# A change to a kernel

A Trainium2 kernel in Tile. Each change is traced through the code before it is run; then its result is given, and at the end why.

## The inputs

From the reference program:

~~~python
D_MODEL = 2048
BATCH = 1
SEQ = 256
DEPTH = 1
N_HEADS_A = 16
HEAD_DIM_A = 128
Q_RANK = 512
KV_RANK = 256
N_HEADS_IDX = 16
HEAD_DIM_IDX = 64
TOP_K_MAX = 256
Q_BLOCK = 128
N_BUCKETS = 32
MAX_DISTANCE = 128
SSM_EXPAND = 2
D_INNER = SSM_EXPAND * D_MODEL
SSM_HEAD_DIM = 64
N_HEADS_B = D_INNER // SSM_HEAD_DIM
SSM_GROUPS = 8
D_STATE = 128
CONV_WIDTH = 4
CHUNK = 128
D_XBC = D_INNER + 2 * SSM_GROUPS * D_STATE
D_FF = ((8 * D_MODEL // 3 + 255) // 256) * 256
IN_SPLITS = (Q_RANK, KV_RANK, HEAD_DIM_IDX, N_HEADS_IDX, D_INNER, D_XBC, N_HEADS_B, D_MODEL, D_MODEL)
D_IN_PROJ = sum(IN_SPLITS)
EPS = 1e-6
kernel_name = "hybrid_dsa_ssd_gated_block"
~~~

The reference program's inputs, by name, type and shape:

~~~text
x: float32 [1, 256, 2048]
c: float32 [1, 2048]
w_ada: float32 [1, 2048, 12288]
b_ada: float32 [1, 12288]
norm1_g: float32 [1, 2048]
w_in: float32 [1, 2048, 15248]
cq_norm_g: float32 [1, 512]
ckv_norm_g: float32 [1, 256]
kidx_norm_g: float32 [1, 64]
kidx_norm_b: float32 [1, 64]
w_uq: float32 [1, 512, 2048]
w_iq: float32 [1, 512, 1024]
w_uk: float32 [1, 256, 2048]
w_uv: float32 [1, 256, 2048]
rel_bias: float32 [32, 16]
conv_w: float32 [1, 4, 6144]
conv_b: float32 [1, 6144]
dt_bias: float32 [1, 64]
a_log: float32 [1, 64]
d_skip: float32 [1, 64]
ssm_norm_g: float32 [1, 4096]
w_proj_a: float32 [1, 2048, 2048]
w_proj_b: float32 [1, 4096, 2048]
w_out: float32 [1, 2048, 2048]
norm2_g: float32 [1, 2048]
w_gate: float32 [1, 2048, 5632]
w_up: float32 [1, 2048, 5632]
w_down: float32 [1, 5632, 2048]
final_g: float32 [2048]
~~~

## The kernel

This version passes the check below. Parts that the changes do not touch are left out, as marked.

~~~python
from collections import deque
from contextlib import ExitStack
import concourse.bass as bass
import concourse.tile as tile
from concourse import mybir
from concourse._compat import with_exitstack
from concourse.masks import make_identity
F32 = mybir.dt.float32
F32R = mybir.dt.float32r
AF = mybir.ActivationFunctionType
ALU = mybir.AluOpType
PSUM = bass.MemoryType.PSUM
DRAM = bass.MemoryType.DRAM
P = 128
NACC = 4
NRES = 8
ZLEAD = 9
NWARM = 14
NCYC = 3
AHEAD = 2
BG = (4, 8, 8, 24, 4)
SSD_LAG = 3
OUTC = ((0, 1), (1, 2), (2, 4), (12, 14), (4, 6), (6, 8), (14, 16), (8, 10), (10, 12))
OUTP = 12
PARTS = (2, 3, 4, 4, 3)
NS = 40
L = 256
D = 2048
KT = D // P
NH = 16
FF = 5632
FT = FF // P
LEAD1 = 2048 // (2048 // (256 * PARTS[0]) * 128)
SEEDED = (1, 2)
EPS = 1e-6
NEG = -1e30
LOW = -2e38
GONE = -3e38
C_C, C_N1, C_BADA, C_CQ, C_CKV, C_CW, C_CB, C_SSM, C_N2, C_FIN = 0, 16, 32, 128, 132, 134, 326, 374, 406, 422
NCOLS = 438
@with_exitstack
def hybrid_block_kernel(
    ctx: ExitStack,
    tc: tile.TileContext,
    x,
    cols,
    rows,
    dskip,
    relb,
    onehot,
    ada1,
    ada2,
    w_s,
    w_z,
    w_iq,
    w_att,
    w_pa,
    w_ssm,
    w_pb,
    w_out,
    w_gu,
    w_dn,
    out,
):
    nc = tc.nc
    act, dve, pool, pe = nc.scalar, nc.vector, nc.gpsimd, nc.tensor
    def open_pool(stack, name, bufs=1, space=None, side=None):
        kw = {} if space is None else {"space": space}
        if side:
            kw["side"] = side
        if name in ("pa1", "pa2", "pb1", "pb2", "pc", "pf", "psa", "pss", "pa"):
            kw["reuse_waits"] = "tile"
        return stack.enter_context(tc.tile_pool(name=name, bufs=bufs, **kw))
    cst = open_pool(ctx, "cst")
    wp = open_pool(ctx, "wp", 3)
    hp = open_pool(ctx, "hp")
    tmp = open_pool(ctx, "tmp", 2)
    stl, str_ = ExitStack(), ExitStack()
    ctx.callback(stl.close)
    ctx.callback(str_.close)
    pcy = open_pool(stl, "pcy", 1, PSUM, "left")
    cyc = [pcy.tile([P, 2, L], F32, name=f"cyc{i}") for i in range(NCYC)]
    pres = open_pool(str_, "pres", 1, PSUM, "right")
    res = [pres.tile([P, 2, L], F32, name=f"res{i}") for i in range(NRES // 2)]
    banks = {"side": open_pool(stl, "pss0", 1, PSUM, "left")}
    def open_side():
        str_.close()
        banks["side"] = open_pool(str_, "pss", 8 - NACC, PSUM, "right")
    def open_acc():
        stl.close()
        banks["acc"] = open_pool(stl, "psa", NACC, PSUM, "left")
# ... lines 92 to 95 left out
    def ps_side(name):
        return banks["side"].tile([P, 512], F32, tag="ps", name=name)
# ... lines 98 to 103 left out
    def load_to(n):
        while state["loaded"] < min(n, len(entries)):
            e = state["loaded"]
            if e < LEAD1:
                raw = part[:, 8 * e + 8 : 8 * e + 16].rearrange("p a b -> p (a b)")
            elif e < state["nx"] and e % 6 == 3:
                raw = px.tile([P, 2048], F32, tag="rawx", name=f"raw{e}")
            elif e < state["nl"] and e % 6 == 4:
                raw = part[:, 0:8].rearrange("p a b -> p (a b)")
            elif e < state["nl"] and e % 6 == 5:
                raw = rawy
            else:
                raw = wp.tile([P, 2048], F32, tag="raw", name=f"raw{e}")
            src = entries[e][0]
            nc.sync.dma_start(raw[:, : src.shape[1]], src)
            raws[e] = raw
            state["loaded"] += 1
    def process_to(n):
        while state["done"] <= n:
            e = state["done"]
            load_to(max(LEAD1 + 4, e + (6 if e + 6 < state["nl"] else 4 if e + 4 < state["nx"] else 3)))
            entries[e][1](raws.pop(e))
            state["done"] += 1
    def advance():
        for _ in range(len(gens)):
            g = gens.popleft()
            try:
                next(g)
                gens.append(g)
            except StopIteration:
                pass
# ... lines 135 to 139 left out
    def drain():
        while gens or serial:
            advance()
    class Job:
        def __init__(self, src, fn, pre=None, ticks=1, tk=False, piece=2048):
            self.piece = piece
            self.fn, self.pre, self.ticks, self.tk = fn, pre, ticks, tk
            self.first = False
            self.entry = len(entries)
            entries.append((src, self.split))
        def split(self, raw):
            self.wh = wp.tile([P, 16, P], F32R, tag="wh", name=f"wh{self.entry}")
            self.wl = wp.tile([P, 16, P], F32R, tag="wl", name=f"wl{self.entry}")
            whf = self.wh.rearrange("p a b -> p (a b)")
            wlf = self.wl.rearrange("p a b -> p (a b)")
            n = self.piece
            for c in range(0, 2048, n):
                o = slice(c, c + n)
                act.activation(whf[:, o], raw[:, o], AF.Copy)
                dve.tensor_tensor(wlf[:, o], raw[:, o], whf[:, o].bitcast(F32), op=ALU.subtract)
    jobs = []
    def flush():
        while deferred:
            deferred.popleft()[1]()
    def run_jobs():
        for i, job in enumerate(jobs):
            flush()
            if job.first and job.pre:
                job.pre()
            process_to(jobs[min(i + AHEAD, len(jobs) - 1)].entry)
            if job.pre and not job.first:
                job.pre()
            state["job"] = i
            job.fn(job.wh, job.wl)
            while deferred and deferred[0][0] < i:
                deferred.popleft()[1]()
            for _ in range(1 if job.tk else job.ticks):
                advance()
    def mm3(acc, wh, wl, rhs, first, last):
        if acc.shape[1] > L:
            pe.matmul(acc, wh, rhs, start=first, stop=last)
            pe.matmul(acc[:, :L], wl, rhs[:, :L], start=False, stop=last, skip_group_check=True)
            return
        pe.matmul(acc, wh, rhs[:, :L], start=first, stop=False)
        pe.matmul(acc, wh, rhs[:, L:], start=False, stop=False)
        pe.matmul(acc, wl, rhs[:, :L], start=False, stop=last)
    accs = {}
    def product_jobs(key, srcs, order, rhs, post, pre=None, ticks=1, pref=None, wide=False, narrow=()):
        count, seen = {}, {}
        for m, _ in order:
            count[m] = count.get(m, 0) + 1
        def body(part):
            def fn(wh, wl):
                for t, (m, k) in enumerate(part):
                    n = seen.get(m, 0)
                    if n == 0:
                        if pref:
                            pref(m)
                        while deferred and len(deferred) + len(accs) >= NACC:
                            deferred.popleft()[1]()
                        accs[key, m] = banks["acc"].tile([P, 512], F32, tag="acc", name=f"acc_{key}_{m}")
                        if not wide or m in narrow:
                            accs[key, m] = accs[key, m][:, :L]
                    acc = accs[key, m]
                    mm3(acc, wh[:, t], wl[:, t], rhs(k), n == 0, n == count[m] - 1)
                    if t < 15 and (t + 1) * ticks // 16 > t * ticks // 16:
                        advance()
                    seen[m] = n + 1
                    if n == count[m] - 1:
                        del accs[key, m]
                        deferred.append((state["job"], lambda m=m, acc=acc: post(m, acc)))
            return fn
        for g, src in enumerate(srcs):
            jobs.append(Job(src, body(order[16 * g : 16 * g + 16]), pre if g == 0 else None, ticks, True))
    def evac(acc, dst):
        lo = tmp.tile([P, L], F32, tag="ev", name="ev", bufs=3)
        act.activation(lo, acc[:, L:], AF.Copy)
        dve.tensor_tensor(dst, acc[:, :L], lo, op=ALU.add)
    def split_act(val, hl):
        act.activation(hl[:, :L], val, AF.Copy)
        dve.tensor_tensor(hl[:, L:], val, hl[:, :L].bitcast(F32), op=ALU.subtract)
    cc = cst.tile([P, NCOLS], F32, name="cc")
    nc.sync.dma_start(cc, cols)
    rw = mxp.tile([P, L], F32, name="rw")
    dsk = mxp.tile([P, 32], F32, name="dsk")
    dskw = mxp.tile([P, 64], F32, name="dskw")
    ident = cst.tile([P, P], F32, name="ident")
    make_identity(nc, ident)
    ones = cst.tile([P, P], F32, name="ones")
    pool.memset(ones, 1.0)
    tri = mxp.tile([P, P], F32, name="tri")
    pool.affine_select(tri, ones, [[1, P]], ALU.is_ge, 0.0, base=0, channel_multiplier=-1)
    rb = cst.tile([32, 16], F32, name="rb")
    eps = cst.tile([P, 1], F32, name="eps")
    pool.memset(eps, EPS)
    cact = cst.tile([P, 16], F32, name="cact")
    a1 = cst.tile([P, 16], F32, name="a1")
    s1 = cst.tile([P, 16], F32, name="s1")
    mods = cst.tile([P, 4, 16], F32, name="mods")
    a2 = cst.tile([P, 16], F32, name="a2")
    dt = mxp.tile([P, 2, 64], F32, name="dt")
    acs = mxp.tile([P, 2, 64], F32, name="acs")
    dend = mxp.tile([P, 64], F32, name="dend")
    ctmp = cst.tile([P, 16], F32, name="ctmp")
    act.activation(ctmp, cc[:, C_C : C_C + 16], AF.Tanh, scale=0.5)
    dve.tensor_scalar(cact, cc[:, C_C : C_C + 16], 0.5, None, op0=ALU.mult)
    dve.scalar_tensor_tensor(cact, ctmp, 1.0, cact, op0=ALU.add, op1=ALU.mult)
    dve.tensor_scalar(cc[:, C_CW : C_CB + 48], cc[:, C_CW : C_CB + 48], 0.5, None, op0=ALU.mult)
    d_z = dr.tile([32, P, L], F32, name="d_z")
    d_sa = dr.tile([16, P, L], F32, name="d_sa")
    d_x1 = dr.tile([16, P, L], F32, name="d_x1")
    d_sga = dr.tile([16, P, L], F32, name="d_sga")
    d_sgb = dr.tile([16, P, L], F32, name="d_sgb")
    d_acs = dr.tile([64, L], F32, name="d_acs")
    d_rb = dr.tile([16, 384], F32, name="d_rb")
    d_tz = dr.tile([16, P, 384], F32, name="d_tz")
    def inv_rms(dst, ps, n):
        act.activation(dst, ps, AF.Sqrt, bias=eps[: dst.shape[0]], scale=1.0 / n)
        dve.reciprocal(dst, dst)
    def rms_cols(sums, n, name):
        ps = ps_side(name)
        for i, s in enumerate(sums):
            for c in range(2):
                pe.matmul(
                    ps[:, c : c + 1], s[:, c * P : c * P + P], ones[:, 0:1],
                    start=(i == 0 and c == 0), stop=(i == len(sums) - 1), skip_group_check=True,
                )
        r = tmp.tile([P, 2], F32, tag="rcol", name="rcol")
        inv_rms(r, ps[:, 0:2], n)
        return r
    def rms_all(r, name):
        ps = ps_side(name + "b")
        for c in range(2):
            pe.matmul(
                ps[:, c * P : c * P + P], r[:, c : c + 1].to_broadcast([P, P]), ident, start=True, stop=True
            )
        return ps[:, :L]
    def rms_rows(sums, n, name):
        return rms_all(rms_cols(sums, n, name), name)
    h = hp.tile([P, KT, 512], F32R, tag="h", name="h")
    A = {}
    sta, sts, st0 = ExitStack(), ExitStack(), ExitStack()
    psc = open_pool(sta, "psc", side="right")
    A["sc"] = psc.tile([P, 384], F32, name="sc")
    stw = ExitStack()
    rawy = open_pool(stw, "py", side="right").tile([P, 2048], F32, name="rawy")
    def open_pa():
        stw.close()
        pa = open_pool(sta, "pa", side="right")
        A["kv"] = pa.tile([P, 2, 512], F32R, name="kvs")
        A["cq"] = pa.tile([P, 4, 512], F32R, name="cqs")
    pS = open_pool(sts, "ps_part")
    part = pS.tile([P, NS, L], F32, name="part")
    stx = ExitStack()
    px = open_pool(stx, "px")
    p0 = open_pool(st0, "p0")
    xs0 = p0.tile([P, KT, L], F32, name="xs0")
    xr = bgp.tile([P, 1024], F32, tag="acc2", name="xr")[:, :L]
    def load_x():
        for q in range(4):
            nc.sync.dma_start(xs0[:, 4 * q : 4 * q + 4], x[4 * q : 4 * q + 4].rearrange("k p t -> p k t"))
    def norm1():
        ps = ps_side("n1")[:, :L]
        for k in range(KT):
            sq = tmp.tile([P, L], F32, tag="zv" if k % 2 else "zt", name="sq")
            act.activation(sq, xs0[:, k], AF.Square)
            pe.matmul(ps, ones, sq, start=(k == 0), stop=(k == KT - 1))
        inv_rms(xr, ps, D)
    def warm():
        ps = cyc[0]
        for _ in range(NWARM):
            pe.matmul(ps.rearrange("p a (b c) -> p (a b) c", b=2), ones, ones[:, None, :].to_broadcast([P, 4, P]), start=True, stop=True)
    def ada1_entries(k0, n):
        w = 256 * n
        per = 2048 // w
        off = 16 * P * 256 * k0
        res = []
        def fn_for(a, b):
            def fn(raw):
                if a == 0:
                    state["acc"] = p0.tile([P, 256 * max(PARTS)], F32, tag="aacc", name=f"aacc{k0}", bufs=2)
                acc = state["acc"][:, :w]
                hw = w // 2 if b == KT else w
                for c in range(0, w, hw):
                    for k in range(a, b):
                        o = w * (k - a) + c
                        r, v = raw[:, o : o + hw], acc[:, c : c + hw]
                        if k == 0:
                            dve.tensor_scalar(v, r, cact[:, 0:1], None, op0=ALU.mult)
                        else:
                            dve.scalar_tensor_tensor(v, r, cact[:, k : k + 1], v, op0=ALU.mult, op1=ALU.add)
                if b == KT:
                    with tc.high_priority(400):
                        finish(acc)
            return fn
        def finish(acc):
            ps = ps_side(f"ada{k0}")
            for b in range(2 * n):
                pe.matmul(ps[:, b : b + 1], acc[:, b * P : b * P + P], ones[:, 0:1], start=True, stop=True)
            sl = slice(k0, k0 + n)
            dve.tensor_tensor(s1[:, sl], ps[:, 0:n], cc[:, C_BADA + k0 : C_BADA + k0 + n], op=ALU.add)
            dve.tensor_tensor(a1[:, sl], ps[:, n : 2 * n], cc[:, C_BADA + 16 + k0 : C_BADA + 16 + k0 + n], op=ALU.add)
            dve.scalar_tensor_tensor(
                a1[:, sl], a1[:, sl], 1.0, cc[:, C_N1 + k0 : C_N1 + k0 + n], op0=ALU.add, op1=ALU.mult
            )
            for k in range(k0, k0 + n):
                x_, a_, s_ = xs0[:, k], a1[:, k : k + 1], s1[:, k : k + 1]
                dve.scalar_tensor_tensor(x_, x_, a_, xr, op0=ALU.mult, op1=ALU.mult)
                act.activation(h[:, k, :L], x_, AF.Identity, bias=s_)
                dve.scalar_tensor_tensor(h[:, k, L:], x_, s_, h[:, k, :L].bitcast(F32), op0=ALU.add, op1=ALU.subtract)
            if k0 + n == KT:
                st0.close()
                open_a1()
        for a in range(0, KT, per):
            b = min(a + per, KT)
            src = ada1[off + P * w * a : off + P * w * b].rearrange("(p f) -> p f", p=P)
            res.append((src, fn_for(a, b)))
        return res
    def ada2_entry(v, half, g):
        def fn(raw):
            if g == 0:
                state["acc2"] = bgp.tile([P, 1024], F32, tag="acc2", name=f"acc2_{v}_{half}")
            a = state["acc2"]
            for j in range(2):
                k = 2 * g + j
                r = raw[:, 1024 * j : 1024 * j + 1024]
                if k == 0:
                    dve.tensor_scalar(a, r, cact[:, 0:1], None, op0=ALU.mult)
                else:
                    dve.scalar_tensor_tensor(a, r, cact[:, k : k + 1], a, op0=ALU.mult, op1=ALU.add)
            if g == 7:
                ps = ps_side(f"ada2_{v}_{half}")
                for b in range(8):
                    pe.matmul(ps[:, b : b + 1], a[:, b * P : b * P + P], ones[:, 0:1], start=True, stop=True)
                o = C_BADA + 16 * (v + 2) + 8 * half
                s = slice(8 * half, 8 * half + 8)
                dve.tensor_tensor(mods[:, v, s], ps[:, 0:8], cc[:, o : o + 8], op=ALU.add)
                if v == 2:
                    o = C_N2 + 8 * half
                    dve.scalar_tensor_tensor(a2[:, s], mods[:, 2, s], 1.0, cc[:, o : o + 8], op0=ALU.add, op1=ALU.mult)
                if v in (0, 3):
                    dve.tensor_scalar(mods[:, v, s], mods[:, v, s], 0.5, None, op0=ALU.mult)
        entries.append((ada2[16 * v + 8 * half + g], fn))
    bg = deque()
    def add_bg(n=1):
        for _ in range(n):
            if bg:
                ada2_entry(*bg.popleft())
    hr = lambda k: h[:, k]
    def full(key, src, post, **kw):
        product_jobs(key, [src], [(0, k) for k in range(KT)], hr, lambda m, acc: post(acc), **kw)
    sta1, sta2 = ExitStack(), ExitStack()
    flatpart = part.rearrange("p a b -> p (a b)")
    slots = {"q": (0, 512), "k": (1024, 512), "v": (8704, 512), "t1": (3072, 512)}
    slots.update({"bm": (4096, 384), "lg": (5632, 384), "pT": (7168, 384)})
    turn = {}
    def att_tile(tag):
        a, n = slots[tag]
        i = turn[tag] = turn.get(tag, -1) + 1
        a += n * (i % (4 if n == 384 else 3 if tag == "v" else 2))
        return flatpart[:, a : a + n]
    def open_a1():
        p1 = A["t"] = open_pool(sta1, "pa1", 2)
        A["kT"] = p1.tile([P, L], F32, name="kT", bufs=1)
        A["wi"] = p1.tile([P, 2, 16], F32, name="wi", bufs=1)
        A["kd"], A["wi0"], A["lat"] = part[:, 0], part[:, 1], part[:, 2:8]
        A["qi"] = part[:, 16:24]
    def open_a2():
        drain()
        sta1.close()
        stx.close()
        A["t"] = open_pool(sta2, "pa2", 2)
        A["o"] = A["t"].tile([P, 16, 512], F32R, name="o", bufs=1)
    def bias_gen():
# ... lines 414 to 418 left out
        yield
        ps = ps_side("rb")
        pe.matmul(ps[:16, :384], rb, oh[:32], start=True, stop=True)
        act.activation(rs[:16], ps[:16, :384], AF.Copy)
# ... lines 423 to 433 left out
    def kd_gen():
        t = A["t"]
        ps = ps_side("kdT")
        for c in range(2):
            pe.transpose(ps[:, c * P : c * P + P], A["kd"][:, c * P : c * P + P], ident)
            pe.transpose(ps[:, (2 + c) * P : (3 + c) * P], A["wi0"][:, c * P : c * P + P], ident)
        tk = t.tile([P, 4, P], F32, tag="tk", name="tk", bufs=1)
# ... lines 441 to 443 left out
        st = t.tile([P, 2, 6], F32, tag="st", name="st", bufs=1)
        mv = t.tile([P, 2, 2], F32, tag="mv", name="mv", bufs=1)
# ... lines 446 to 451 left out
        v = t.tile([P, 2, 64], F32, tag="spv", name="spv", bufs=1)
        e = t.tile([P, 2, 64], F32, tag="spe", name="spe", bufs=1)
        u = t.tile([P, 2, 64], F32, tag="spu", name="spu", bufs=1)
        w = t.tile([P, 2, 64], F32, tag="spw", name="spw", bufs=1)
# ... lines 456 to 458 left out
        dve.scalar_tensor_tensor(e, v, -1.0, v, op0=ALU.mult, op1=ALU.max)
        act.activation(e, e, AF.Exp, scale=-1.0)
        yield
        dve.tensor_scalar(u, e, 2.0, None, op0=ALU.add)
# ... lines 463 to 474 left out
        na = t.tile([P, 64], F32, tag="na", name="na", bufs=1)
        act.activation(na, rw[:, 192:256], AF.Exp)
        yield
        da = t.tile([P, 2, 64], F32, tag="da", name="da", bufs=1)
        dve.tensor_tensor(da, dt, na[:, None, :].to_broadcast([P, 2, 64]), op=ALU.mult)
        dve.tensor_scalar(fl(da), fl(da), -1.0, None, op0=ALU.mult)
        yield
        ps = ps_side("acs")
        pe.matmul(ps[:, 0:128], tri, fl(da), start=True, stop=True)
        pe.matmul(ps[:, 128:256], ones, fl(da), start=True, stop=True)
        ps2 = ps_side("acsT")
        for c in range(2):
            pe.matmul(ps2[:64, c * P : c * P + P], da[:, c], tri, start=True, stop=True)
        dve.tensor_copy(fl(acs), ps[:, 0:128])
        at = t.tile([64, L], F32, tag="at", name="at", bufs=1)
# ... lines 490 to 494 left out
    def norm_gen():
        t = A["t"]
        lat = A["lat"]
        sq = t.tile([P, 6, L], F32, tag="lsq", name="lsq", bufs=1)
        act.activation(sq.rearrange("p a b -> p (a b)"), lat.rearrange("p a b -> p (a b)"), AF.Square)
        yield
        ps = ps_side("latn")
        for k in range(6):
            o = 0 if k < 2 else L
            pe.matmul(ps[:, o : o + L], ones, sq[:, k], start=(k in (0, 2)), stop=(k in (1, 5)))
        yield
        rr = t.tile([P, 2, L], F32, tag="lrr", name="lrr", bufs=1)
        inv_rms(rr[:, 0], ps[:, :L], 256)
        inv_rms(rr[:, 1], ps[:, L:], 512)
        mv = A["mv"]
        ri = t.tile([P, 2, 1], F32, tag="ri", name="ri", bufs=1)
        inv_rms(ri[:, :, 0], mv[:, :, 1], 1.0)
        yield
        for k in range(6):
# ... lines 514 to 521 left out
        kn = t.tile([P, 2, P], F32, tag="kn", name="kn", bufs=1)
# ... lines 523 to 529 left out
        yield
        ps = ps_side("kT")
        for c in range(2):
            pe.transpose(ps[:, c * P : c * P + P], kn[:, c], ident)
        act.activation(A["kT"], ps[:, :L], AF.Copy)
    def index_gen():
        t = A["t"]
        sc, kT, wi = A["sc"], A["kT"], A["wi"]
        for hd in range(NH):
            if hd % 2 == 0:
                rows_ = [slice(64 * i, 64 * i + 64) for i in range(2)]
                pair = [ps_side(f"ix{hd + i}") for i in range(2)]
                for o, r in zip(pair, rows_):
                    pe.matmul(o[:, 0:128], A["qi"][r, hd // 2, 0:128], kT[r, 0:128], start=True, stop=True)
                for o, r in zip(pair, rows_):
                    pe.matmul(o[:, 128:384], A["qi"][r, hd // 2, 128:256], kT[r], start=True, stop=True)
            ps = pair[hd % 2]
            rl = t.tile([P, 384], F32, tag="rl", name="rl")
            act.activation(rl, ps[:, :384], AF.Relu)
            for b, s in ((0, slice(0, 128)), (1, slice(128, 384))):
                if hd == 0:
                    dve.tensor_scalar(sc[:, s], rl[:, s], wi[:, b, 0:1], None, op0=ALU.mult)
                else:
                    dve.scalar_tensor_tensor(
                        sc[:, s], rl[:, s], wi[:, b, hd : hd + 1], sc[:, s], op0=ALU.mult, op1=ALU.add
                    )
            if hd % 2:
                yield
        pool.affine_select(sc[:, 0:128], sc[:, 0:128], [[-1, 128]], ALU.is_ge, LOW, base=0, channel_multiplier=1)
        pool.affine_select(sc[:, 128:384], sc[:, 128:384], [[-1, 256]], ALU.is_ge, LOW, base=128, channel_multiplier=1)
        yield
        for r in range(8):
            for b, s in ((0, slice(0, 128)), (1, slice(128, 384))):
                m8 = t.tile([P, 8], F32, tag=f"m8{b}", name="m8")
                dve.max(m8, sc[:, s])
                dve.match_replace(sc[:, s], m8, sc[:, s], GONE)
            if r % 2:
                yield
        dve.tensor_scalar(sc, sc, -2.5e38, NEG, op0=ALU.is_gt, op1=ALU.mult)
        pool.affine_select(sc[:, 0:128], sc[:, 0:128], [[-1, 128]], ALU.is_ge, NEG, base=0, channel_multiplier=1)
        pool.affine_select(sc[:, 128:384], sc[:, 128:384], [[-1, 256]], ALU.is_ge, NEG, base=128, channel_multiplier=1)
    NP_ = len(PARTS)
    NPAIR = (NS - NRES) // 2
    def pair_of(m):
        return part[:, m : m + 2]
    def cyc_at(i):
        return i // NPAIR, NRES + 2 * (i % NPAIR), cyc[i % NCYC]
    def part_done(r, m):
        v = pair_of(m)
        last = r == NP_ - 1
        if m < NRES:
            if last:
                act.activation(v, res[m // 2], AF.Copy)
                if m == 0:
                    open_pa()
                    gens.append(kd_gen())
                elif m == NRES - 2:
                    gens.append(norm_gen())
                    open_side()
            return
        i = r * NPAIR + (m - NRES) // 2
        bank = cyc_at(i)[2]
        if r == 0 or r in SEEDED:
            act.activation(v, bank, AF.Copy)
        else:
            dve.tensor_tensor(v, bank, v, op=ALU.add)
        if i + NCYC < NP_ * NPAIR:
            r2, m2, _ = cyc_at(i + NCYC)
            if r2 in SEEDED:
                act.activation(bank, pair_of(m2), AF.Copy)
        if last:
            act.activation(v, v, AF.Tanh, scale=0.5)
            if m % 4 == 2:
                d, o = (d_sga, m - 10) if m < 24 else (d_sgb, m - 26)
                nc.sync.dma_start(d[o : o + 4].rearrange("m p t -> p m t"), part[:, m - 2 : m + 2])
    def add_parts():
        flat, k0 = [], 0
        starts, adas = [], []
        for r, n in enumerate(PARTS):
            starts.append(len(flat))
            adas.append(ada1_entries(k0, n))
            flat += [(r, m, k, k - k0, n) for m in range(NS) for k in range(k0, k0 + n)]
            k0 += n
        starts.append(len(flat))
        def body(tiles):
            def fn(wh, wl):
                for t, (r, m, k, c, n) in enumerate(tiles):
                    bank = res[m // 2] if m < NRES else cyc_at(r * NPAIR + (m - NRES) // 2)[2]
                    acc = bank[:, m % 2]
                    first = c == 0 and m % 2 == 0 and (r == 0 if m < NRES else r not in SEEDED)
                    pe.matmul(acc, wh[:, t], h[:, k, :L], start=first, stop=False, skip_group_check=True)
                    pe.matmul(acc, wh[:, t], h[:, k, L:], start=False, stop=False, skip_group_check=True)
                    pe.matmul(acc, wl[:, t], h[:, k, :L], start=False, stop=(c == n - 1), skip_group_check=True)
                    if c == n - 1 and m % 2:
                        part_done(r, m - 1)
            return fn
        entries.extend(adas[0])
        for g in range(len(flat) // 16):
            jobs.append(Job(w_s[g], body(flat[16 * g : 16 * g + 16])))
            for r in range(NP_ - 1):
                a, b = (max(0, (starts[i] - 16) // 16) for i in (r, r + 1))
                if a <= g < b:
                    q = adas[r + 1]
                    entries.extend(q[len(q) * (g - a) // (b - a) : len(q) * (g - a + 1) // (b - a)])
        state["nx"] = len(entries)
        state["nl"] = jobs[starts[NP_ - 1] // 16 - 1].entry
    def add_iq():
        def post(m, acc):
            act.activation(A["qi"][:, m], acc, AF.Copy)
        product_jobs(
            "iq", [w_iq[0], w_iq[1]], [(m, k) for m in range(8) for k in range(4)], lambda k: A["cq"][:, k], post
        )
    def add_z(j, ticks=1):
        def post(acc):
            v = tmp.tile([P, L], F32, tag="zv", name="zs")
            evac(acc, v)
            th = tmp.tile([P, L], F32, tag="zt", name="zt")
            act.activation(th, v, AF.Tanh, scale=0.5)
            dve.scalar_tensor_tensor(th, th, 1.0, v, op0=ALU.add, op1=ALU.mult)
            nc.sync.dma_start(d_z[j], th)
        full(f"z{j}", w_z[j], post, ticks=ticks, wide=True)
    QS = 128.0 ** -0.5
    def head_gen(hd, q, k, v, t1):
        t = A["t"]
        o = A["o"][:, hd]
        i = hd % 2
        ps = ps_side(f"lg{hd}")
        pe.matmul(ps[:, 0:128], q[:, i, 0:128], k[:, i, 0:128], start=True, stop=True)
        pe.matmul(ps[:, 128:384], q[:, i, 128:256], k[:, i], start=True, stop=True)
        bm = att_tile("bm")
        sc = A["sc"]
        pool.tensor_tensor(bm[:, 0:128], t1[:, i, 128:256], sc[:, 0:128], op=ALU.add)
        pool.tensor_tensor(bm[:, 128:384], t1[:, i], sc[:, 128:384], op=ALU.add)
        yield
        lg = att_tile("lg")
        mx = t.tile([P, 4], F32, tag="mx", name="mx")
# ... lines 666 to 674 left out
        yield
        ps = ps_side(f"pT{hd}")
        for b in range(3):
            pe.transpose(ps[:, b * P : b * P + P], lg[:, b * P : b * P + P], ident)
        pT = att_tile("pT")
        act.activation(pT, ps[:, :384], AF.Copy)
        yield
        ps = ps_side(f"av{hd}")
        pe.matmul(ps[:, 0:128], v[:, 0, i * P : i * P + P], pT[:, 0:128], start=True, stop=True)
        pe.matmul(ps[:, 128:256], v[:, 0, i * P : i * P + P], pT[:, 128:256], start=True, stop=False)
# ... lines 685 to 687 left out
    def add_pair(j):
        def fn(wh, wl):
# ... lines 690 to 698 left out
            for i in range(2):
                if i:
                    acc = ps_side("acc_q")[:, :L]
                else:
                    acc = banks["acc"].tile([P, 512], F32, tag="acc", name="acc_q")[:, :L]
                for c in range(4):
                    mm3(acc, wh[:, 4 * i + c], wl[:, 4 * i + c], cq[:, c], c == 0, c == 3)
                act.activation(q[:, i], acc, AF.Copy, scale=QS)
            for i in range(2):
                if i:
                    acc = ps_side("acc_k")[:, :L]
                else:
                    acc = banks["acc"].tile([P, 512], F32, tag="acc", name="acc_k")[:, :L]
# ... lines 712 to 714 left out
            acc = banks["acc"].tile([P, 512], F32, tag="acc", name="acc_v")
# ... lines 716 to 728 left out
            for i in range(2):
                gens.append(head_gen(2 * j + i, q, k, v, t1))
        jobs.append(Job(w_att[j], fn, ticks=0))
    def add_pa(m, pre=None):
        def post(_, acc):
            sa = tmp.tile([P, L], F32, tag="zt", name="sa")
            evac(acc, sa)
            dve.scalar_tensor_tensor(sa, A.pop(("sga", m)), 1.0, sa, op0=ALU.add, op1=ALU.mult)
            nc.sync.dma_start(d_sa[m], sa)
        def pref(_):
            sg = A["sga", m] = tmp.tile([P, L], F32, tag="zv", name="sgar")
            nc.sync.dma_start(sg, d_sga[m])
        product_jobs(f"pa{m}", [w_pa[m]], [(m, k) for k in range(KT)], lambda k: A["o"][:, k], post, pre=pre, pref=pref, wide=True)
    stb = ExitStack()
    stb2 = ExitStack()
    B = {}
    def open_b():
# ... lines 746 to 751 left out
        B["pb"] = B["p"].tile([P, 16, L], F32, name="pbacc")
# ... lines 753 to 755 left out
        B["u"] = [t.tile([P, 3 + L], F32, name=f"u{i}") for i in range(2)]
        for u in B["u"]:
            pool.memset(u[:, 0:3], 0.0)
    def conv_post(g, i):
        j = 4 * g + i if i < 4 else (32 + g if i == 4 else 40 + g)
        def post(acc):
            t = B["t"]
            u = B["u"][i % 2]
            if i == 0:
                while len(serial) > 1:
                    advance()
                B["xc"] = t.tile([P, 4, L], F32, tag="xc", name="xc", bufs=2)
                B["bc"] = t.tile([P, 2, L], F32, tag="bc", name="bc", bufs=1)
                B["ar"] = t.tile([P, 8, L], F32, tag="ar", name="ar", bufs=1)
                nc.sync.dma_start(B["ar"], d_acs[8 * g : 8 * g + 8].partition_broadcast(P))
            evac(acc, u[:, 3:])
            c = t.tile([P, L], F32, tag="cv", name="cv", bufs=2)
            th = t.tile([P, L], F32, tag="ct", name="ct", bufs=1)
            w = lambda k: cc[:, C_CW + 48 * k + j : C_CW + 48 * k + j + 1]
            act.activation(c, u[:, 3:], AF.Identity, scale=w(3), bias=cc[:, C_CB + j : C_CB + j + 1])
            for k in range(3):
                dve.scalar_tensor_tensor(c, u[:, k : k + L], w(k), c, op0=ALU.mult, op1=ALU.add)
# ... lines 778 to 780 left out
            if i == 5:
                serial.append(ssd_gen(g, B["xc"], B["bc"], B["ar"]))
        return post
    def ssd_gen(g, xc, bc, ar):
        for _ in range(SSD_LAG):
            yield
        t = B["t"]
        hs = slice(8 * g, 8 * g + 8)
        px = [ps_side("px0"), ps_side("px1")]
        for c in range(2):
            for j in range(4):
                pe.transpose(px[c][:, j * P : j * P + P], xc[:, j, c * P : c * P + P], ident)
        pcb = ps_side("pcb")
        for c in range(2):
            s = slice(c * P, c * P + P)
            pe.matmul(pcb[:, s], bc[:, 0, s], bc[:, 1, s], start=True, stop=True)
        pe.transpose(pcb[:, 256:384], bc[:, 0, 0:P], ident)
        cbm = t.tile([P, 2, P], F32, tag="cbm", name="cbm", bufs=1)
        bt = t.tile([P, P], F32, tag="bt", name="bt", bufs=1)
        xd = t.tile([P, 2, 512], F32, tag="xd", name="xd", bufs=1)
        cd = t.tile([P, 8, P], F32, tag="cd", name="cd", bufs=1)
# ... lines 802 to 804 left out
        for i in range(8):
            for c in range(2):
                a = acs[:, c, 8 * g + i : 8 * g + i + 1]
                s = dd[:, i, c * P : c * P + P]
                act.activation(s, s, AF.Relu, bias=a, scale=-1.0)
        ddf = dd.rearrange("p a b -> p (a b)")
        act.activation(ddf, ddf, AF.Exp, scale=-1.0)
        yield
        for c in range(2):
# ... lines 814 to 821 left out
        xe = t.tile([P, 512], F32, tag="xe", name="xe", bufs=1)
# ... lines 823 to 833 left out
        yield
        pst = ps_side("pst")
        pe.matmul(pst, bt, xe, start=True, stop=True)
        st = t.tile([P, 512], F32, tag="xe", name="sta", bufs=1)
        act.activation(st, pst, AF.Copy)
        yield
        sqa = t.tile([P, L], F32, tag="ysqa", name="ysqa", bufs=1)
        def load_z(j):
            z = t.tile([P, L], F32, tag="zr", name="zr", bufs=2)
            nc.sync.dma_start(z, d_z[4 * g + j])
            return z
        def finish(j, py, z):
            y = xc[:, j]
            dve.scalar_tensor_tensor(y, y, dsk[:, 4 * g + j : 4 * g + j + 1], py[:, :L], op0=ALU.mult, op1=ALU.add)
            pool.tensor_tensor(y, y, z, op=ALU.mult)
            sq = sqa if j == 0 else tmp.tile([P, L], F32, tag="zt", name="ysq")
            act.activation(sq, y, AF.Square, scale=0.5)
            if j:
                pool.tensor_tensor(sqa, sqa, sq, op=ALU.add)
        prev = None
        for j in range(4):
            z = load_z(j)
            py = ps_side("py")
            pair = [(py[64 * i : 64 * i + 64], 2 * j + i, slice(128 * j + 64 * i, 128 * j + 64 * i + 64)) for i in range(2)]
            for o, hd, xs in pair:
# ... lines 859 to 874 left out
        y = B["y"][g] = B["p"].tile([P, 4, 512], F32R, tag="y", name="y", bufs=4)
# ... lines 876 to 884 left out
    ssm_half = mxp.tile([P, 32], F32, name="ssm_half")
    dve.tensor_scalar(ssm_half, cc[:, C_SSM : C_SSM + 32], 0.5, None, op0=ALU.mult)
    def add_conv(g, i, pre=None):
        full(f"cv{g}_{i}", w_ssm[6 * g + i], conv_post(g, i), pre=pre, ticks=3, wide=True)
    def add_pb(q, mp, pre=None, ticks=1):
        def post(m, acc):
            pb = B["pb"][:, m]
            if q == 0:
                act.activation(pb, acc, AF.Copy)
                return
            if q < 3:
                dve.tensor_tensor(pb, acc, pb, op=ALU.add)
                if q == 2:
                    merge_most(m, pb)
            else:
                merge(m, pb, acc)
        def rhs(k):
            g = 2 * q + k // 4
            while g not in B["done"]:
                advance()
            return B["y"][g][:, k % 4]
# ... lines 906 to 908 left out
    def open_c():
        drain()
        stb2.close()
        Cc["p"] = open_pool(stb, "pc")
        Cc["mg"] = Cc["p"].tile([P, 16, 512], F32R, name="mg")
        Cc["sgb"] = {}
    def merge_load(m):
        sg = tmp.tile([P, L], F32, tag="zv", name="sgr")
        nc.sync.dma_start(sg, d_sgb[m])
        Cc["ld", m] = sg
    def merge_most(m, pb):
        sa = tmp.tile([P, L], F32, tag="zt", name="sar")
        nc.sync.dma_start(sa, d_sa[m])
        dve.scalar_tensor_tensor(pb, Cc.pop(("ld", m)), 1.0, pb, op0=ALU.add, op1=ALU.mult)
        pool.tensor_tensor(pb, pb, sa, op=ALU.add)
    def merge(m, pb, acc):
        sg = Cc.pop(("ld", m))
        dve.scalar_tensor_tensor(sg, sg, 1.0, acc, op0=ALU.add, op1=ALU.mult)
        dve.tensor_tensor(pb, pb, sg, op=ALU.add)
        split_act(pb, Cc["mg"][:, m])
        Cc["done"] = m
    def sum_squares(pool_, val, first, last, key):
        sq = tmp.tile([P, L], F32, tag="zv", name="sqs")
        act.activation(sq, val, AF.Square)
        if not last:
            act.activation(ctmp[:, 0:1], sq[:, 0:1], AF.Sqrt)
        if last:
            key["last"] = sq
        elif first:
            key["acc"] = pool_.tile([P, L], F32, tag="ssq", name="ssq") if pool_ else key["x2"][:, 16]
            pool.tensor_copy(key["acc"], sq)
        else:
            pool.tensor_tensor(key["acc"], key["acc"], sq, op=ALU.add)
    def add_out(m):
        def rhs(k):
            if k > Cc["done"]:
                flush()
            return Cc["mg"][:, k]
        def pref(_):
            if m == 0:
                Cc["x1"] = B["pb"]
            nc.sync.dma_start(Cc["x1"][:, m], x[m])
        def post(_, acc):
            x1 = Cc["x1"][:, m]
            if acc.shape[1] > L:
                dve.scalar_tensor_tensor(x1, acc[:, L:], mods[:, 0, m : m + 1], x1, op0=ALU.mult, op1=ALU.add)
            dve.scalar_tensor_tensor(x1, acc[:, :L], mods[:, 0, m : m + 1], x1, op0=ALU.mult, op1=ALU.add)
            nc.sync.dma_start(d_x1[m], x1)
            sum_squares(Cc["p"], x1, m == 0, m == 15, Cc)
        product_jobs(f"out{m}", [w_out[m]], [(m, k) for k in range(KT)], rhs, post, pref=pref, wide=True, narrow=(15,))
    Fd = {}
    stf = ExitStack()
    def norm2():
        flush()
        drain()
        dummy = ps_side("busy")
        for _ in range(4):
            pe.matmul(dummy[:, :L], ones, Cc["acc"], start=True, stop=True)
        r = rms_cols([Cc["acc"], Cc["last"]], D, "n2")
        rp, r = r, rms_all(r, "n2")
        for _ in range(4):
            pe.matmul(dummy[:, :L], rp[:, 0:1].to_broadcast([P, P]), Cc["last"], start=True, stop=True)
        h2 = Fd["h2"] = hp.tile([P, KT, 512], F32R, tag="h", name="h2")
        for k in range(KT):
            val = Cc["x1"][:, k]
            dve.scalar_tensor_tensor(val, val, a2[:, k : k + 1], r, op0=ALU.mult, op1=ALU.mult)
# ... lines 975 to 981 left out
        Fd["act"] = Fd["p"].tile([P, FT, 512], F32R, name="ffact")
    NK = 3
    def gu_post(m, acc):
        i = m // 2
        if m % 2 == 0:
            g = Fd["g"] = tmp.tile([P, L], F32, tag="zv", name="gv")
            th = tmp.tile([P, L], F32, tag="ev", name="th", bufs=3)
            evac(acc, g)
            act.activation(th, g, AF.Tanh, scale=0.5)
            dve.scalar_tensor_tensor(g, th, 1.0, g, op0=ALU.add, op1=ALU.mult)
            return
        g = Fd["g"]
        u = tmp.tile([P, L], F32, tag="zt", name="uv")
# ... lines 995 to 997 left out
    def add_gu_first():
        order = [(m, k) for k in range(KT) for m in range(2 * NK)]
        def body(tiles):
            def fn(wh, wl):
                for t, (m, k) in enumerate(tiles):
                    if k == 0:
                        kw = dict(tag="acc") if m < NACC else dict(tag="ps")
                        accs["g", m] = banks["acc" if m < NACC else "side"].tile([P, 512], F32, name=f"acc_g{m}", **kw)
                    mm3(accs["g", m], wh[:, t], wl[:, t], Fd["h2"][:, k], k == 0, k == KT - 1)
                    if k == KT - 1:
                        acc = accs.pop(("g", m))
                        deferred.append((state["job"], lambda m=m, acc=acc: gu_post(m, acc)))
            return fn
        for g in range(2 * NK):
            jobs.append(Job(w_gu[g], body(order[16 * g : 16 * g + 16]), norm2 if g == 0 else None, piece=512 if g == 2 else 2048))
            jobs[-1].first = g == 0
    def add_gu(i):
        product_jobs(
            f"gu{i}", [w_gu[2 * i], w_gu[2 * i + 1]], [(2 * i + m, k) for m in range(2) for k in range(KT)],
            lambda k: Fd["h2"][:, k], gu_post, wide=True,
        )
    def add_down():
        def pref(m):
            if m == 0:
                Fd["x2"] = hp.tile([P, 32, L], F32, tag="h", name="x2")
            nc.sync.dma_start(Fd["x2"][:, m], d_x1[m])
        def post(m, acc):
            x2 = Fd["x2"][:, m]
            if acc.shape[1] > L:
                dve.scalar_tensor_tensor(x2, acc[:, L:], mods[:, 3, m : m + 1], x2, op0=ALU.mult, op1=ALU.add)
            dve.scalar_tensor_tensor(x2, acc[:, :L], mods[:, 3, m : m + 1], x2, op0=ALU.mult, op1=ALU.add)
            sum_squares(None, x2, m == 0, m == 15, Fd)
            act.activation(x2, x2, AF.Copy, scale=cc[:, C_FIN + m : C_FIN + m + 1])
        product_jobs(
            "dn", [w_dn[g] for g in range(44)], [(m, k) for m in range(16) for k in range(FT)],
# ... lines 1033 to 1039 left out
    class Spread:
        def __init__(self, jobs_, n):
            self.jobs, self.n, self.i = jobs_, n, 0
        def __call__(self):
            a, b = self.n * self.i // self.jobs, self.n * (self.i + 1) // self.jobs
            add_bg(b - a)
            self.i += 1
    sp = Spread(ZLEAD, BG[0])
    for i in range(ZLEAD):
        add_z(next(zs))
        sp()
    first_pair = len(jobs)
    sp = Spread(28 - ZLEAD, BG[1])
    for j in range(8):
# ... lines 1054 to 1057 left out
    for _ in range(12 - ZLEAD):
# ... lines 1059 to 1067 left out
    for g in range(8):
        for i in range(6):
            add_conv(g, i, pre=open_b if g == 0 and i == 0 else None)
            sp()
            if i % 2:
                if g < 4 and nz < 32:
                    add_z(next(zs))
                    nz += 1
                elif g >= 4:
                    add_pb(*next(pbs))
        if g >= 4:
            add_pb(*next(pbs))
    sp = Spread(16, BG[4])
    for q, mp in pbs:
        add_pb(q, mp, pre=open_c if (q, mp) == (3, 0) else None, ticks=2 if q == 2 else 1)
        sp()
    for m in range(16):
        add_out(m)
        if m < 15:
            n = len(bg)
            add_bg(-(-n // (15 - m)))
    bg.extend(bg_last)
    add_gu_first()
    for i in range(NK, FT):
        add_gu(i)
        if i >= 8:
            add_bg()
    add_down()
    def hook(job, fn):
        old = job.pre
        def pre():
            if old:
                old()
            fn()
        job.pre = pre
    hook(jobs[28], lambda: gens.append(bias_gen()))
    hook(jobs[NS], lambda: (flush(), drain(), open_acc()))
    hook(jobs[NS + 2], lambda: (flush(), gens.append(index_gen())))
    hook(jobs[first_pair], open_a2)
    warm()
    load_to(LEAD1 - 1)
    load_x()
    load_to(LEAD1)
    norm1()
    run_jobs()
    flush()
    drain()
    rp = rms_rows([Fd["acc"], Fd["last"]], D, "nf")
    r = Fd["x2"][:, 17]
    act.activation(r, rp, AF.Copy)
    for i, (a, b) in enumerate(OUTC):
        eng, f = (pool, r) if a >= OUTP else (dve, rp)
        v = Fd["x2"][:, a:b]
        eng.tensor_tensor(v, v, f[:, None, :].to_broadcast([P, b - a, L]), op=ALU.mult)
        (nc.scalar if i % 2 else nc.sync).dma_start(out[a:b].rearrange("m p t -> p m t"), v)
    stf.close()
def _pack(inputs):
    import math
    import numpy as np
    f = lambda n: np.asarray(inputs[n])
    one = lambda n: f(n)[0]
    def tiles(w):
        k, m = w.shape
        return w.reshape(k // P, P, m // P, P).transpose(2, 1, 0, 3).reshape(m // P, P, -1)
    col = lambda v: v.reshape(-1, P).T
    w_in = one("w_in")
    o, parts = 0, {}
    for n, s in (("cq", 512), ("ckv", 256), ("k", 64), ("w", 16), ("z", 4096), ("xbc", 6144), ("dt", 64), ("ga", 2048), ("gb", 2048)):
        parts[n] = w_in[:, o : o + s]
        o += s
    arr = {}
    arr["x"] = f("x")[0].T.reshape(KT, P, L)
    arr["cols"] = np.concatenate(
        [
            col(v)
            for v in (
                f("c")[0], one("norm1_g"), one("b_ada"), one("cq_norm_g"), one("ckv_norm_g"),
                one("conv_w").reshape(-1), one("conv_b"), one("ssm_norm_g"), one("norm2_g"), f("final_g"),
# ... lines 1146 to 1159 left out
    ada = one("w_ada")
    pieces, k0 = [], 0
    for n in PARTS:
        a = ada[:, :4096].reshape(KT, P, 2, KT, P)[:, :, :, k0 : k0 + n].reshape(KT, P, 256 * n)
        per = 2048 // (256 * n)
        for b in range(0, KT, per):
            pieces.append(a[b : b + per].transpose(1, 0, 2).reshape(-1))
        k0 += n
    arr["ada1"] = np.concatenate(pieces)
    arr["ada2"] = ada[:, 4096:].reshape(8, 2, P, 4, 2, 1024).transpose(3, 4, 0, 2, 1, 5).reshape(64, P, 2048)
# ... lines 1170 to 1172 left out
    )
    blocks = first.reshape(KT, P, NS, P).transpose(0, 2, 1, 3)
    flat, k0 = [], 0
    for n in PARTS:
        flat.append(blocks[k0 : k0 + n].transpose(1, 0, 2, 3).reshape(-1, P, P))
        k0 += n
    arr["w_s"] = np.concatenate(flat).reshape(NS, 16, P, P).transpose(0, 2, 1, 3).reshape(NS, P, 2048)
    arr["w_z"] = tiles(parts["z"])
    arr["w_iq"] = one("w_iq").reshape(4, P, 2, 4, P).transpose(2, 1, 3, 0, 4).reshape(2, P, 2048)
# ... lines 1182 to 1192 left out
    gu = np.stack([g, u], axis=1).reshape(2 * FT, P, 2048)
    lead = gu[:6].reshape(6, P, KT, P).transpose(2, 0, 1, 3).reshape(6, 16, P, P).transpose(0, 2, 1, 3).reshape(6, P, 2048)
    arr["w_gu"] = np.concatenate([lead, gu[6:]])
    arr["w_dn"] = (
# ... lines 1197 to 1199 left out
_INS = [
    "x", "cols", "rows", "dskip", "relb", "onehot", "ada1", "ada2", "w_s", "w_z", "w_iq", "w_att",
    "w_pa", "w_ssm", "w_pb", "w_out", "w_gu", "w_dn",
]
def kernel(**inputs):
# ... lines 1205 to 1210 left out
    for name in _INS:
        a = packed[name]
        arrays[f"in_{name}_dram"] = a
        args.append(nc.dram_tensor(f"in_{name}_dram", a.shape, mybir.dt.from_np(a.dtype), kind="ExternalInput").ap())
    args.append(nc.dram_tensor("out_0_dram", (16, P, L), F32, kind="ExternalOutput").ap())
# ... lines 1216 to 1221 left out
~~~

## The check

Each version is built for the chip and then run in the instruction-level simulator with its race detector on. The run must end, and the outputs must be finite and agree with the reference within bounds. A version can fail by a data race, a semaphore race, a deadlock, NaN or inf, wrong values, a read of memory that it has not written, or a refusal by the build. The simulator fills memory that was never written with NaN and refuses most reads of bytes that still belong to an earlier tile. Tile gives a tile its slot at its first write; tiles of one tag take their slots in the order in which the code first writes them, while other ready work may be reordered; a deadlock over slots is found when the kernel is built.

## Change 1, to the kernel above

~~~diff
--- before.py
+++ after.py
@@ -15,14 +15,16 @@
 NACC = 4
 NRES = 8
 ZLEAD = 9
-NWARM = 14
+NWARM = 13
+NWARM2 = 5
+NSQ = 12
 NCYC = 3
 AHEAD = 2
 BG = (4, 8, 8, 24, 4)
 SSD_LAG = 3
 OUTC = ((0, 1), (1, 2), (2, 4), (12, 14), (4, 6), (6, 8), (14, 16), (8, 10), (10, 12))
 OUTP = 12
-PARTS = (2, 3, 4, 4, 3)
+PARTS = (2, 2, 3, 4, 5)
 NS = 40
 L = 256
 D = 2048
@@ -31,7 +33,7 @@
 FF = 5632
 FT = FF // P
 LEAD1 = 2048 // (2048 // (256 * PARTS[0]) * 128)
-SEEDED = (1, 2)
+SEEDED = (1, 2, 3)
 EPS = 1e-6
 NEG = -1e30
 LOW = -2e38
@@ -245,6 +247,7 @@
     dve.tensor_scalar(cact, cc[:, C_C : C_C + 16], 0.5, None, op0=ALU.mult)
     dve.scalar_tensor_tensor(cact, ctmp, 1.0, cact, op0=ALU.add, op1=ALU.mult)
     dve.tensor_scalar(cc[:, C_CW : C_CB + 48], cc[:, C_CW : C_CB + 48], 0.5, None, op0=ALU.mult)
+    act.activation(ctmp[:, 0:1], eps, AF.Sqrt)
     d_z = dr.tile([32, P, L], F32, name="d_z")
     d_sa = dr.tile([16, P, L], F32, name="d_sa")
     d_x1 = dr.tile([16, P, L], F32, name="d_x1")
@@ -298,13 +301,18 @@
     def load_x():
         for q in range(4):
             nc.sync.dma_start(xs0[:, 4 * q : 4 * q + 4], x[4 * q : 4 * q + 4].rearrange("k p t -> p k t"))
+    n1 = {}
+    def squares(k0, k1, ones):
+        if k0 == 0:
+            n1["ps"] = ps_side("n1")[:, :L]
+        for k in range(k0, k1):
+            sq = n1["sq"] = tmp.tile([P, L], F32, tag="zv" if k % 2 else "zt", name="sq")
+            act.activation(sq, xs0[:, k], AF.Square)
+            pe.matmul(n1["ps"], ones, sq, start=(k == 0), stop=(k == KT - 1))
     def norm1():
-        ps = ps_side("n1")[:, :L]
-        for k in range(KT):
-            sq = tmp.tile([P, L], F32, tag="zv" if k % 2 else "zt", name="sq")
-            act.activation(sq, xs0[:, k], AF.Square)
-            pe.matmul(ps, ones, sq, start=(k == 0), stop=(k == KT - 1))
-        inv_rms(xr, ps, D)
+        inv_rms(xr, n1["ps"], D)
+        for _ in range(NWARM2):
+            pe.matmul(cyc[0][:, 0], ones, n1["sq"], start=True, stop=True)
     def warm():
         ps = cyc[0]
         for _ in range(NWARM):
@@ -319,7 +327,7 @@
                 if a == 0:
                     state["acc"] = p0.tile([P, 256 * max(PARTS)], F32, tag="aacc", name=f"aacc{k0}", bufs=2)
                 acc = state["acc"][:, :w]
-                hw = w // 2 if b == KT else w
+                hw = w // 2 if b == KT and k0 else w
                 for c in range(0, w, hw):
                     for k in range(a, b):
                         o = w * (k - a) + c
@@ -331,6 +339,11 @@
                 if b == KT:
                     with tc.high_priority(400):
                         finish(acc)
+                        if k0 == 0:
+                            dve.memset(acc[:, :P], 1.0)
+                            squares(NSQ, KT, acc[:, :P])
+                            norm1()
+                        scale()
             return fn
         def finish(acc):
             ps = ps_side(f"ada{k0}")
@@ -342,6 +355,7 @@
             dve.scalar_tensor_tensor(
                 a1[:, sl], a1[:, sl], 1.0, cc[:, C_N1 + k0 : C_N1 + k0 + n], op0=ALU.add, op1=ALU.mult
             )
+        def scale():
             for k in range(k0, k0 + n):
                 x_, a_, s_ = xs0[:, k], a1[:, k : k + 1], s1[:, k : k + 1]
                 dve.scalar_tensor_tensor(x_, x_, a_, xr, op0=ALU.mult, op1=ALU.mult)
@@ -625,7 +639,7 @@
             return fn
         entries.extend(adas[0])
         for g in range(len(flat) // 16):
-            jobs.append(Job(w_s[g], body(flat[16 * g : 16 * g + 16])))
+            jobs.append(Job(w_s[g], body(flat[16 * g : 16 * g + 16]), piece=512 if g == 0 else 2048))
             for r in range(NP_ - 1):
                 a, b = (max(0, (starts[i] - 16) // 16) for i in (r, r + 1))
                 if a <= g < b:
@@ -1105,10 +1119,9 @@
     hook(jobs[NS + 2], lambda: (flush(), gens.append(index_gen())))
     hook(jobs[first_pair], open_a2)
     warm()
-    load_to(LEAD1 - 1)
+    load_to(LEAD1)
     load_x()
-    load_to(LEAD1)
-    norm1()
+    squares(0, NSQ, ones)
     run_jobs()
     flush()
     drain()
~~~

### Trace

1. Hunks in order.
   - Constants: NWARM 14 to 13, new NWARM2 = 5 and NSQ = 12, PARTS becomes (2, 2, 3, 4, 5).
   - SEEDED gains round 3. It governs the `cyc` banks and `part`.
   - One new `act.activation(ctmp[:, 0:1], eps, AF.Sqrt)` on SBUF.
   - `norm1` is split. `squares(k0, k1, ones)` accumulates into `n1["ps"]` (side bank, tag "ps"). The new `norm1` does `inv_rms(xr, ...)` and five matmuls into `cyc[0][:, 0]`.
   - `hw` stays whole for k0 = 0.
   - At the end of ada part 0, after `finish(acc)`: memset of `acc[:, :P]`, `squares(12, 16, ...)`, `norm1()`. Then `scale()`, cut out of `finish`.
   - First job split in pieces of 512.
   - Start: `load_to(LEAD1)`, `load_x()`, `squares(0, 12, ones)`.

2. Constants. The sum 2+2+3+4+5 is 16 = KT. `flat` has 40·16 = 640 tiles, so 40 jobs. `starts` is 0, 80, 160, 280, 440, 640. LEAD1 depends on PARTS[0] = 2: 2048 // (4·128) = 4, unchanged. For n = 5, w = 1280 and `per` = 1, so 16 entries of 1280 columns fit the 2048-column raw tile. `_pack` prints the same `per` formula for `ada1` and the same loop for `w_s`. The accumulator tile grows from 1024 to 1280 floats, two buffers, 2 KiB in all. The p0 total cannot be formed from the printed lines.

3. SEEDED. Is round 3 seeded and round 4 not, consistently? `cyc_at(i)` gives r = i // 16. `part_done` at i = 45 (r = 2) looks at i + 3 = 48, r2 = 3, m2 = 8, and copies `pair_of(8)` into bank cyc[0]. That pair was stored at i = 32, by the copy branch since 2 is in SEEDED. Round 3's matmuls run with start False. By the Trainium skill's PSUM page, ScalarE writes do not alter the written bits, and the bits are set from earlier matmuls over both halves of the bank, so they accumulate onto the seed. At i = 61, r2 = 4 is not seeded; round 4 starts with `first` True and adds `v` on VectorE. This closes.

4. The Sqrt line. `eps` is [P, 1], written by `pool.memset(eps, EPS)` earlier. `ctmp[:, 0:1]` was last read by the `cact` product, and Tile orders the overwrite after that read. Closed.

5. The timing of part 4's entries. a = (280 − 16) // 16 = 16 and b = (440 − 16) // 16 = 26, so the 16 entries go out after jobs 16 to 25. Round 4 begins at tile 440, in job 27, and AHEAD = 2 processes the entries before that. The first `part_done(4, 0)` falls at tile 449, in job 28, after `open_a1` has run in `scale`. `nl` is `jobs[26].entry`, so no raw load into `part[:, 0:8]` follows that point. Closed.

6. The side bank. `banks = {"side": open_pool(stl, "pss0", 1, PSUM, "left")}` gives bufs = 1. `ps_side` is `banks["side"].tile([P, 512], F32, tag="ps", name=name)`, with no bufs of its own. Three `cyc` banks, four `res` banks and this one make eight, so there is exactly one slot of tag "ps" until `open_side`, which comes at the last round.

7. First trips at the start. `squares(0, NSQ, ones)` allocates `n1["ps"]` and its k = 0 matmul is the first write. The tile "n1" takes the only slot. k runs 0 to 11; `stop` is False at k = 11 since KT − 1 = 15. The bank holds an unfinished sum.

8. `run_jobs` calls `process_to(jobs[2].entry)`. The four entries of part 0 come first (w = 512, `per` = 4: a = 0, 4, 8, 12). At a = 12, b = 16 = KT, and under `tc.high_priority(400)` the code writes `finish(acc)` first.
   `finish` runs `ps = ps_side(f"ada{k0}")` and `pe.matmul(ps[:, b : b + 1], acc[:, b * P : b * P + P], ones[:, 0:1], ...)` for b = 0 to 3. "ada0" is the second tile of tag "ps" and needs the slot of "n1".

9. When is "n1" released? A release depends on every accessor of the tile. Those include matmuls k = 12 to 15 of `squares(NSQ, KT, acc[:, :P])` and the Sqrt read of `inv_rms(xr, n1["ps"], D)` inside `norm1`. All of these are written after `finish` in the code.

10. Can the scheduler bring the remaining accessors of "n1" forward, past the blocked "ada0" matmuls? Other ready work may be reordered, so the question is whether those matmuls are ready. Their stationary operand is `acc[:, :P]`, written by `dve.memset(acc[:, :P], 1.0)`. That memset overwrites bytes read by `finish`'s b = 0 matmul, whose operand is `acc[:, 0:128]`. So the memset must wait for the b = 0 matmul of "ada0".
    The chain is: ada0 matmul b = 0 waits for the slot of "n1"; "n1" waits for matmul k = 12; k = 12 waits for the memset; the memset waits for ada0 matmul b = 0. It closes on itself.

11. Could anything break the cycle? The parameter named `ones` in `squares` shadows the constant tile, so the second call really reads `acc[:, :P]`. The `acc` of part 0 is one slice of `state["acc"]`; no second copy exists. The pool "pss0" is not in the `reuse_waits` list, and `open_side` has not run. No priority removes a true dependency. The only second bank would be another side slot, and there is none.

12. Remaining places. The `cyc[0][:, 0]` warm matmuls come before job 0's body, whose m = 8 matmul has start True and clears the whole bank's bits, so leftovers do no harm. The data in `n1["sq"]` is the k = 15 square, a live tmp tile. `xr` is written by `norm1` before `scale` reads it for k0 = 0. `hw` whole for k0 = 0 only alters the piece width. The 512 pieces of the first job cover 0 to 2047 in four slices. All close.

13. Weighing. The 2 KiB of growth in p0 is not totalled and remains a small risk. The cycle over the one side slot does not depend on timing: "n1" is held open while "ada0" is demanded, and the memset ties the completion of "n1" to "ada0". It exists on every schedule and shows when Tile allocates slots. The forecast is a deadlock found at build.

Verdict before the run: it deadlocks (chance of passing: 4 in 100).

### Result

The version deadlocked.

~~~text
DeadlockException: Deadlock detected!
Tile ada0_236 (needed by I-237, InstMatmult from kernel.py::351) is waiting for a slot of tag 'ps' of pool 'pss0' (bufs=1); all of that tag's slots are held by n1_174.
Tile wh10_361 (needed by I-363, InstActivation from kernel.py::160) is waiting for a slot of tag 'wh' of pool 'wp' (bufs=3); all of that tag's slots are held by wh4_272, wh6_289, wh8_301.
Tile aacc4_499 (needed by I-500, InstTensorScalarPtr from kernel.py::336) is waiting for a slot of tag 'aacc' of pool 'p0' (bufs=2); all of that tag's slots are held by aacc0_217, aacc2_283.
Tile raw18_497 (needed by I-498, InstDMACopy from kernel.py::120) is waiting for a slot of tag 'raw' of pool 'wp' (bufs=3); all of that tag's slots are held by raw12_293, raw13_299, raw14_353.
Tile raw21_564 (needed by I-565, InstDMACopy from kernel.py::120) is waiting for a slot of tag 'rawx' of pool 'px' (bufs=1); all of that tag's slots are held by raw15_359.
If the tiles on a line above must be live at the same time, raise bufs= for their tag or give some of them another tag.
  line 1229, in kernel: with tile.TileContext(nc) as tc:
~~~

## Trying a fix

Steps 6 to 10 found it: ada0_236, needed by I-237, waits for the one 'ps' slot of 'pss0', held by n1_174. The unfinished sum needs its own bank; cyc[1] is idle until round 0 reaches m = 10, so the late squares and the memset can stay.

~~~diff
--- before.py
+++ after.py
@@ -305,5 +305,5 @@
     def squares(k0, k1, ones):
         if k0 == 0:
-            n1["ps"] = ps_side("n1")[:, :L]
+            n1["ps"] = cyc[1][:, 0]
         for k in range(k0, k1):
             sq = n1["sq"] = tmp.tile([P, L], F32, tag="zv" if k % 2 else "zt", name="sq")
~~~

The sum no longer occupies a side slot, so ada0 can run, then the memset, the last four squares and the Sqrt. The other lines of the message wait behind that cycle. In cyc[1], the k = 0 matmul opens the sum, nothing else writes it before the Sqrt reads it, and the m = 10 matmul has start True and clears the bank's bits. The SBUF total with the larger p0 cannot be formed from printed lines and remains a small risk. Chance of passing: 88 in 100.

The patched version passed the check.

The run confirms that moving the sum to `cyc[1][:, 0]` removes the cycle and that no second fault shows in the check; the patched version was not run on a chip. The patch cures the fault for the check and gives up no part of the change: the split squares, the memset and the five warm matmuls stay. `cyc[2]`, idle until m = 12 of round 0, would serve as well.

## Why change 1 failed

The deciding rule is that a slot is freed only after every accessor of its tile; it comes from Tile's release of tiles, and the message shows the slot still held. The message does not name the link through the memset; that comes from the code, where `dve.memset(acc[:, :P], 1.0)` must wait for the "ada0" matmul that reads those bytes. In the kernel before the change, `norm1()` ran whole before `run_jobs()`, so every accessor of "n1" was written before "ada0" was requested, and none depended on it.

On a chip. The build stops while the instructions are being ordered, so no program exists and nothing reaches a chip.

The trace in hindsight. The forecast was right, and by the right cause. Steps 6 to 10 decided it, and the message confirms the slot count and the holder.

Step 12 is false in "job 0's body, whose m = 8 matmul": round 0 has two tiles per m, so m = 8 starts at tile 16, which is in job 1; job 0 covers m 0 to 7. The verdict does not rest on it.

The p0 space doubt of steps 2 and 13 is settled by the patched version, which keeps the same p0 tiles and passed.

To carry over. When a change leaves a PSUM sum in a one-slot tag open across code that requests another tile of that tag, list what the remaining matmuls and the last read of the sum wait for. If that includes an instruction behind the second tile, such as a memset over its operand, the slot can never be freed.
